# A change to a kernel

A Trainium2 kernel in raw Bass. Each change is traced through the code before it is run; then its result is given, and at the end why.

## The inputs

From the reference program:

~~~python
D_MODEL = 1024
BATCH = 1
SEQ = 256
DEPTH = 2
N_A_LAYERS = DEPTH // 2
N_B_LAYERS = DEPTH - N_A_LAYERS
POOL_WINDOWS = (2, 4, 8, 16)
N_POOL_GROUPS = len(POOL_WINDOWS)
POOL_GROUP = D_MODEL // N_POOL_GROUPS
N_HEADS = 16
QK_NOPE_DIM = 128
QK_ROPE_DIM = 64
QK_DIM = QK_NOPE_DIM + QK_ROPE_DIM
V_DIM = 128
Q_LORA_RANK = 256
KV_LORA_RANK = 128
ROPE_THETA = 10000.0
Q_BLOCK = 128
D_FF = 2816
RMS_EPS = 1e-6
N_EVEN = (DEPTH + 1) // 2
N_ODD = DEPTH // 2
N_NORMS = 6
D_FF_2 = ((8 * D_MODEL // 3 + 127) // 128) * 128
FFN_RES = 0.5
SB_HEADS = 8
SB_HEAD_DIM = 64
SB_WIDTH = SB_HEADS * SB_HEAD_DIM
SB_BLOCK = 128
CONV_CH = D_MODEL // 2
CONV_WIDTH = 31
EVEN_IN = 3 * SB_WIDTH + 2 * CONV_CH
EVEN_OUT = SB_WIDTH + CONV_CH
GLA_HEADS = 4
GLA_KEY = D_MODEL // 2
GLA_VAL = D_MODEL
GLA_DK = GLA_KEY // GLA_HEADS
GLA_DV = GLA_VAL // GLA_HEADS
GATE_RANK = 16
GATE_TAU = 16.0
GLA_CHUNK = 64
ODD_IN = 2 * GLA_KEY + 2 * GLA_VAL + GATE_RANK
NORM_EPS = 1e-6
def setup_inputs(seed=0):
    out = dict(first_inputs(seed))
    for name, value in second_inputs(seed + 1).items():
        if name != "x":
            out[name + "_2"] = value
    return out
def setup_inputs(seed=0):
    import zlib
    import numpy as np
    out = dict(_drawn_inputs(seed))
    spreads = {}
    factors = {'ffn_pre_norm': 2.786,
     'ffn_post_norm': 3.488,
     'kv_in_norm': 7.073,
     'ckv_norm': 7.119,
     'q_lora_norm': 8.0,
     'conv_ln_b_2': 3.471,
     'gla_b_gate_2': 8.0}
    for name, (base, spread) in spreads.items():
        noise = np.random.default_rng([zlib.crc32(name.encode()), seed]).standard_normal(out[name].shape)
        drawn = base * np.exp(spread * noise) if base else spread * noise
        out[name] = __import__('jax').numpy.asarray(drawn.astype(out[name].dtype))
    for name, factor in factors.items():
        out[name] = (out[name] * factor).astype(out[name].dtype)
    return out
~~~

## The kernel

This version passes the check below. Parts that the changes do not touch are left out, as marked.

~~~python
import concourse.bass as bass
from concourse import mybir
from contextlib import ExitStack
P = 128
TOKENS, D, F = 256, 1024, 2816
TT = TOKENS // P
KD = D // P
NF = F // P
HEADS, ROPE, NOPE = 16, 64, 128
GROUP = 4
SB_PAIRS = 4
CONV_W, CONV_TILES = 31, 4
POOL_REACH = 2 * P
GLA_HEADS, GLA_DV = 4, 256
LEVELS = 7
EPS = 1e-6
QK_SCALE = float(NOPE + ROPE) ** -0.5
STAGES = (("ffn", 0), ("pool", 0), ("ffn", 1), ("kv", 0), ("ffn", 2), ("mla", 0), ("ffn", 3), ("final", 0),
          ("ffn", 4), ("hyb", 0), ("ffn", 5), ("ffn", 6), ("gla", 0), ("ffn", 7))
A_TILES = {"ffn": NF, "pool": 1, "kv": 2, "mla": 13, "final": 0, "hyb": 14, "gla": 16}
B_TILES = {"ffn": NF, "mla": 4, "gla": 1}
PRE_GAINS = ("ffn0", "pool", "ffn1", "kv", "ffn2", "mla", "ffn3", "ffn4", "hyb", "ffn5", "ffn6", "gla", "ffn7")
COL = {name: KD * i for i, name in enumerate(PRE_GAINS)}
_at = KD * len(PRE_GAINS)
for _name, _n in (("ones", KD), ("ckv", 1), ("q_lora", 2), ("ln_g", 4), ("ln_b", 4), ("conv_b", 4),
                  ("conv_w", 4 * CONV_W), ("bias_row", 1)):
    COL[_name] = _at
    _at += _n
# ... lines 29 to 35 stand in the diff
        reuse = bool(plan) and plan[-1]["kind"] == "kv"
        late = kind == "ffn" and not reuse
        s = dict(at, kind=kind, i=i, name=name, second=second, reuse=reuse, late=late)
        pre = 0 if reuse else 2
        mid = {"kv": 2, "mla": 2, "hyb": 2, "gla": 8}.get(kind, 0)
        s["norm_mid"] = at["norm"] + pre
        s["norm_post"] = s["norm_mid"] + mid
        s["square_mid"] = at["square"] + pre * (1 if late else 2)
        s["square_post"] = s["square_mid"] + mid
        plan.append(s)
        at["a"] += A_TILES[kind]
        at["b"] += B_TILES.get(kind, 0)
# ... lines 48 to 53 stand in the diff
        at["y"] += kind not in ("kv", "final")
        at["scaled"] += kind != "final" and not reuse and not late
        at["deferred"] += late
    return plan, at
def build(nc, wa, wb, x, cols_in, rows_in, ident_in, trig_in, pool_in, penal_in, sb_in, gla_in, gate_in,
          out, stages=STAGES):
    f32, f32r = mybir.dt.float32, mybir.dt.float32r
    ALU, ACT, AX = mybir.AluOpType, mybir.ActivationFunctionType, mybir.AxisListType
# ... lines 62 to 68 stand in the diff
            return ctx.enter_context(nc.sbuf_tensor(name, shape, dt))
        def sem(name):
            return ctx.enter_context(nc.semaphore(name))
        rawA = [sb(f"rawA{i}", [P, 2048]) for i in range(2)]
# ... lines 73 to 79 left out
        xh = sb("xh", [P, KD, TOKENS], f32r)
        xl = sb("xl", [P, KD, TOKENS], f32r)
        act_s = sb("act_s", [P, 2, TOKENS])
# ... lines 83 to 86 left out
        cols = sb("cols", [P, NCOL])
        ident = sb("ident", [P, P])
        ident_r = sb("ident_r", [P, P], f32r)
        mask_r = sb("mask_r", [P, P], f32r)
        ms = sb("ms", [P, NORMS, 2])
        ms_eps = sb("ms_eps", [P, NORMS])
        rstd = sb("rstd", [P, NORMS])
# ... lines 94 to 96 left out
        ckvh = sb("ckvh", [P, TOKENS], f32r)
        ckvl = sb("ckvl", [P, TOKENS], f32r)
# ... lines 99 to 101 left out
        oh2 = sb("oh2", [P, 8, TOKENS], f32r)
        ol2 = sb("ol2", [P, 8, TOKENS], f32r)
        arena = sb("arena", [P, 15384])
        X = ctx.enter_context(nc.psum_tensor("X", [P, 4, 512], f32))
        Y = ctx.enter_context(nc.psum_tensor("Y", [P, 4, 512], f32))
        def y_tile(t):
            return Y[:, 2 * t:2 * t + 2, :].rearrange("p a b -> p (a b)")
        def x_tile(t):
            return X[:, 2 * t:2 * t + 2, :].rearrange("p a b -> p (a b)")
# ... lines 111 to 116 stand in the diff
            return X[:, k // 2, (k % 2) * TOKENS:(k % 2 + 1) * TOKENS]
        class Region:
            def __init__(self):
                self.at = 0
            def take(self, *shape):
# ... lines 122 to 124 left out
                a = arena[:, self.at:self.at + n]
# ... lines 126 to 140 left out
        kv_s = rg.take(2, P)
        kv_rot = rg.take(2, TOKENS)
        trig = arena[:, 14872:15384].rearrange("p (a b) -> p a b", b=TOKENS)
# ... lines 144 to 197 left out
        a_loaded = [sem(f"a_loaded{i}") for i in range(2)]
        b_loaded = [sem(f"b_loaded{i}") for i in range(2)]
        a_hi, a_lo, a_free = sem("a_hi"), sem("a_lo"), sem("a_free")
        head_loaded, head_hi, head_lo = sem("head_loaded"), sem("head_hi"), sem("head_lo")
        b_hi, b_lo, b_free = sem("b_hi"), sem("b_lo"), sem("b_free")
        x_loaded, const_loaded = [sem("x_loaded0"), sem("x_loaded1")], sem("const_loaded")
        phase_loaded = {k: sem(f"{k}_loaded") for k in ("pool", "mla", "hyb", "gla")}
# ... lines 205 to 211 stand in the diff
        vec_chain = sem("vec_chain")
        gate_psum, up_psum, silu_done = sem("gate_psum"), sem("up_psum"), sem("silu_done")
        prod_done, prod_hi, prod_lo = sem("prod_done"), sem("prod_hi"), sem("prod_lo")
        out_done = sem("out_done")
        kv_psum, kvs_done, ckv_t, ckv_hi, ckv_lo = (sem(n) for n in ("kv_psum", "kvs_done", "ckv_t", "ckv_hi", "ckv_lo"))
        k_rope_done, m_set = sem("k_rope_done"), sem("m_set")
        cq_psum, cqs_done, cq_t, cq_hi, cq_lo = (sem(n) for n in ("cq_psum", "cqs_done", "cq_t", "cq_hi", "cq_lo"))
        mproj_psum, mproj_free = sem("mproj_psum"), [sem("mproj_free0"), sem("mproj_free1")]
        mscore_psum, mmax_done, mexp_done, mp_done = (sem(n) for n in ("mscore_psum", "mmax_done", "mexp_done", "mp_done"))
        mp_t, mpt_done, mo_psum, mo_hi, mo_lo = (sem(n) for n in ("mp_t", "mpt_done", "mo_psum", "mo_hi", "mo_lo"))
        sg_psum, ssig_done, sgated, conv_done = (sem(n) for n in ("sg_psum", "ssig_done", "sgated", "conv_done"))
        sqk_psum, sqk_done, sv_psum, sv_done = (sem(n) for n in ("sqk_psum", "sqk_done", "sv_psum", "sv_done"))
        sz_psum, s_chain, sln_done, ssp_done = (sem(n) for n in ("sz_psum", "s_chain", "sln_done", "ssp_done"))
        sr_psum, sw_done, so_psum = (sem(n) for n in ("sr_psum", "sw_done", "so_psum"))
        smean_psum, scen_done, ssq_done = (sem(n) for n in ("smean_psum", "scen_done", "ssq_done"))
        srstd_psum, sxn_done, scs_done = (sem(n) for n in ("srstd_psum", "sxn_done", "scs_done"))
        s_zeroed = sem("s_zeroed")
        cat_hi, cat_lo = sem("cat_hi"), sem("cat_lo")
        gqk_psum, gqk_done, glr_psum, glr_done = (sem(n) for n in ("gqk_psum", "gqk_done", "glr_psum", "glr_done"))
        ggate_psum, g_chain, gln_done, ggl_done = (sem(n) for n in ("ggate_psum", "g_chain", "gln_done", "ggl_done"))
        ge_psum, gexp_done, gx_done, gs_psum, gsum_done = (sem(n) for n in ("ge_psum", "gexp_done", "gx_done", "gs_psum", "gsum_done"))
        gcross_psum, gcross_done, gv_psum, gv_done = (sem(n) for n in ("gcross_psum", "gcross_done", "gv_psum", "gv_done"))
        gr_gained, level_done, ggl_hi, ggl_lo = sem("gr_gained"), sem("level_done"), sem("ggl_hi"), sem("ggl_lo")
# ... lines 235 to 254 left out
        def wait_y(engine, s, t, half=1):
            engine.wait_ge(y_part, 4 * s["y"] + 2 * t + half + 1)
        def wait_h(engine, s, t, half=1):
# ... lines 258 to 263 left out
        def _(sp):
# ... lines 265 to 305 left out
            for t in range(TT):
                sp.wait_ge(h_done, 4 * (total["update"] - 1) + 2 * t + 2)
# ... lines 308 to 310 left out
        def _(pool):
# ... lines 312 to 315 left out
            def load_row(r):
# ... lines 317 to 319 left out
                if r >= 2:
                    before = [s for s in plan if s["name"] == ROW_USERS[r - 2]][0]
                    pool.wait_ge(h_done, 4 * before["update"] + 4)
                pool.dma_start(row_gain[r % 2][:, :], rows_in[r:r + 1, :].partition_broadcast(P)
                               ).then_inc(row_loaded[r % 2], 16)
            pool.wait_ge(a_hi, 1)
            load_row(0)
# ... lines 327 to 348 stand in the diff
                while pending:
                    load_row(pending.pop())
                for k in before_mixer:
                    if k not in kinds:
                        continue
                    pool.wait_ge(h_done, 4 * s["update"])
                    if k == "mla":
                        pool.dma_start(trig, trig_in).then_inc(phase_loaded[k], 16)
                        pool.dma_start(mask_r[:, :], penal_in).then_inc(phase_loaded[k], 16)
                        nc.gpsimd.tensor_copy(ident_r[:, :], ident[:, :]).then_inc(m_set, 1)
# ... lines 359 to 368 left out
                                       ).then_inc(phase_loaded[k], 16)
                if s["kind"] == "gla":
                    for t in range(TT):
                        pool.wait_ge(gr_done, t + 1)
# ... lines 373 to 382 stand in the diff
                        pending.append(r + 2)
        @block.scalar
        def _(act):
            warmed = []
# ... lines 387 to 390 left out
            def split_A(n, p, part=None):
                if isinstance(n, int) and n >= NA:
                    return
                if part != 1 or isinstance(n, int) and n == 0:
                    act.wait_ge(a_loaded[p], loads(n, p))
                    act.wait_ge(a_free, n + 1)
                cut = slice(0, 2 * D) if part is None else slice(D * part, D * part + D)
                ins = nc.scalar.activation(hiA[p][:, cut], rawA[p][:, cut], ACT.Copy)
                if part != 0:
                    ins.then_inc(a_hi, 1)
            def split_B(n, p):
                act.wait_ge(b_loaded[p], loads(n, p))
                act.wait_ge(b_free, n + 1)
                nc.scalar.activation(hiB[p][:, :], rawB[p][:, :], ACT.Copy).then_inc(b_hi, 1)
            def mean_square(n, src, junk, scale, part=0):
                nc.scalar.activation(junk, src, ACT.Square, scale=scale,
                                     accum_out=ms[:, n, part:part + 1]).then_inc(ms_done, 1)
            def norm_in(s):
                if not s["reuse"]:
                    for t in range(TT):
                        for half in range(2):
                            wait_h(act, s, t, half)
# ... lines 413 to 422 stand in the diff
                    for half in range(2):
                        wait_y(act, s, t, half)
                        if t:
                            act.wait_ge(ms_done, s["square_post"] + half + 1)
                        junk = (act_s, act_h)[half].rearrange("p a b -> p (a b)")
                        mean_square(s["norm_post"] + t, Y[:, 2 * t + half, :], junk, D ** -0.5, half)
            def ffn(s):
                a, b, e = s["a"], s["b"], NF * s["ffn"]
                warm(ACT.Silu)
                if a == 0:
# ... lines 433 to 442 stand in the diff
                split_B(b, b % 2)
                def step(f, p, first=False, last=False):
                    if first:
                        split_A(a + 2, a % 2, 0)
                        if s["late"]:
                            act.wait_ge(root_psum, s["deferred"] + 1)
                            nc.scalar.activation(root, Y[:, 0, 0:TOKENS], ACT.Copy).then_inc(root_done, 1)
# ... lines 450 to 452 left out
                    if s["late"]:
                        act.wait_ge(gate_scaled, NF * s["deferred"] + 1 + f)
                        nc.scalar.activation(act_s[:, p, :], act_s[:, p, :], ACT.Silu).then_inc(silu_done, 1)
                    else:
                        act.wait_ge(gate_psum, e + 1 + f)
                        nc.scalar.activation(act_s[:, p, :], X[:, 2 * p, 0:TOKENS], ACT.Silu).then_inc(silu_done, 1)
                    act.wait_ge(prod_done, e + 1 + f)
                    nc.scalar.activation(act_hh[:, p, :], act_h[:, p, :], ACT.Copy).then_inc(prod_hi, 1)
# ... lines 461 to 468 left out
                step(NF - 1, 1, last=True)
                if s["second"]:
                    norm_out(s)
            def pooling(s):
                norm_in(s)
                xt_hi(s, "pool")
                split_A(s["a"] + 1, (s["a"] + 1) % 2)
            def latent(s):
# ... lines 477 to 489 stand in the diff
                xt_hi(s, "mla")
                split_A(a + 1, (a + 1) % 2)
                split_B(b, b % 2)
                def values(g):
                    for t in range(TT):
                        act.wait_ge(mproj_psum, 8 * g + 1 + t)
                        nc.scalar.activation(m_v[:, g % 2, t, :], X[:, t, :], ACT.Copy
# ... lines 497 to 501 left out
                for k in range(2):
                    act.wait_ge(cq_t, k + 1)
                    nc.scalar.activation(cqh[:, k, :], X[:, 2 + k, 0:TOKENS], ACT.Copy,
                                         scale=cols[:, COL["q_lora"] + k:COL["q_lora"] + k + 1]).then_inc(cq_hi, 1)
# ... lines 506 to 642 left out
            def gla(s):
# ... lines 644 to 661 left out
                for t in range(TT):
                    act.wait_ge(ggate_psum, t + 1)
                    sl = slice(512 * t, 512 * t + 512)
                    nc.scalar.activation(g_abs[:, sl], Y[:, 1 + t, :], ACT.Abs).then_inc(g_chain, 1)
                for t in range(TT):
                    sl = slice(512 * t, 512 * t + 512)
# ... lines 668 to 670 left out
                for t in range(TT):
                    sl = slice(512 * t, 512 * t + 512)
# ... lines 673 to 710 left out
                    mean_square(s["norm_mid"] + c, y_tile(t)[:, GLA_DV * i:GLA_DV * (i + 1)],
                                act_s[:, c % 2, :], GLA_DV ** -0.5)
# ... lines 713 to 740 left out
        def _(dve):
            chain = [0]
            def link(ins, now=True):
                chain[0] += 1
                ins.then_inc(vec_chain, 1)
                if now:
                    dve.wait_ge(vec_chain, chain[0])
            def split_A(n, p):
                if isinstance(n, int) and n >= NA:
                    return
                dve.wait_ge(a_hi, n + 1)
                nc.vector.tensor_tensor(loA[p][:, :], rawA[p][:, :], hiA[p][:, :].bitcast(f32),
                                        ALU.subtract).then_inc(a_lo, 1)
            def split_B(n, p):
                dve.wait_ge(b_hi, n + 1)
                nc.vector.tensor_tensor(loB[p][:, :], rawB[p][:, :], hiB[p][:, :].bitcast(f32),
                                        ALU.subtract).then_inc(b_lo, 1)
            def add_eps(n, square, halves=True):
                dve.wait_ge(ms_done, square)
                nc.vector.tensor_scalar(ms_eps[:, n:n + 1], ms[:, n, 0:1], ms[:, n, 1:2] if halves else EPS,
                                        EPS if halves else None, ALU.add, *([ALU.add] if halves else [])
                                        ).then_inc(eps_done, 1)
            def norm_in(s, dst=None, src=None):
                for t in range(TT):
                    add_eps(s["norm"] + t, s["square"] + 2 * t + 2)
                for t in range(TT):
                    n = s["norm"] + t
                    dve.wait_ge(rstd_done, n + 1)
                    nc.vector.tensor_scalar((dst or diag)(t), src(t) if src else ident[:, :], rstd[:, n:n + 1],
                                            None, ALU.mult).then_inc(diag_done, 1)
# ... lines 771 to 778 stand in the diff
                dve.wait_ge(row_loaded[r % 2], 16 * (r // 2 + 1))
                return row_gain[r % 2]
            def update(s, factor):
                if not s["second"]:
                    for t in range(TT):
                        for half in range(2):
                            cut = HALF[half]
                            wait_y(dve, s, t, half)
                            nc.vector.scalar_tensor_tensor(h[:, t, cut], Y[:, 2 * t + half, :], factor, h[:, t, cut],
                                                           ALU.mult, ALU.add).then_inc(h_done, 1)
                    return
                gain = wait_row(s)
                chain0 = chain[0]
                def weighted(t, half):
                    cut = HALF[half]
                    dve.wait_ge(ms_done, s["square_post"] + 2 * t + half + 1)
                    link(nc.vector.scalar_tensor_tensor(xs[:, t, cut], Y[:, 2 * t + half, :], factor, gain[:, cut],
                                                        ALU.mult, ALU.mult), now=False)
                def add(t, half):
                    cut, n = HALF[half], s["norm_post"] + t
                    dve.wait_ge(vec_chain, chain0 + 2 * t + half + 1)
                    dve.wait_ge(rstd_done, n + 1)
                    nc.vector.scalar_tensor_tensor(h[:, t, cut], xs[:, t, cut], rstd[:, n:n + 1], h[:, t, cut],
                                                   ALU.mult, ALU.add).then_inc(h_done, 1)
                weighted(0, 0)
                weighted(0, 1)
                add(0, 0)
                weighted(1, 0)
                add(0, 1)
                weighted(1, 1)
                add(1, 0)
                add(1, 1)
            def ffn(s):
                a, b, e = s["a"], s["b"], NF * s["ffn"]
                if a == 0:
# ... lines 814 to 825 stand in the diff
                def step(f, p, first=False, last=False):
                    split_B(b + f, (b + p) % 2)
                    up = X[:, 2 * p + 1, 0:TOKENS]
                    if s["late"]:
                        if first:
                            dve.wait_ge(root_done, s["deferred"] + 1)
                        dve.wait_ge(gate_psum, e + 1 + f)
                        nc.vector.tensor_tensor(act_s[:, p, :], X[:, 2 * p, 0:TOKENS], root, ALU.mult
                                                ).then_inc(gate_scaled, 1)
                        dve.wait_ge(up_psum, e + 1 + f)
                        nc.vector.tensor_tensor(act_h[:, p, :], up, root, ALU.mult).then_inc(up_scaled, 1)
                        dve.wait_ge(up_scaled, NF * s["deferred"] + 1 + f)
                        up = act_h[:, p, :]
                    dve.wait_ge(silu_done, e + 1 + f)
                    dve.wait_ge(up_psum, e + 1 + f)
# ... lines 841 to 843 left out
                    nc.vector.tensor_tensor(act_hl[:, p, :], act_h[:, p, :], act_hh[:, p, :].bitcast(f32),
                                            ALU.subtract).then_inc(prod_lo, 1)
# ... lines 846 to 855 left out
            def pooling(s):
# ... lines 857 to 860 left out
                gain = wait_row(s)
                for t in range(TT):
                    for half in range(2):
# ... lines 864 to 866 left out
                        nc.vector.tensor_tensor(h[:, t, cut], xs[:, t, cut], h[:, t, cut], ALU.add).then_inc(h_done, 1)
            def final(s):
                gain = wait_row(s)
                for t in range(TT):
                    n = s["norm"] + t
                    add_eps(n, s["square"] + 2 * t + 2)
                    dve.wait_ge(rstd_done, n + 1)
                    for half in range(2):
                        cut = HALF[half]
                        nc.vector.scalar_tensor_tensor(h[:, t, cut], h[:, t, cut], rstd[:, n:n + 1], gain[:, cut],
                                                       ALU.mult, ALU.mult).then_inc(h_done, 1)
            def rotate(out_ap, straight, swapped, tmp, done):
                chain[0] += 2
                nc.vector.tensor_tensor(tmp[:, 0, :], straight, trig[:, 0, :], ALU.mult).then_inc(vec_chain, 1)
                nc.vector.tensor_tensor(tmp[:, 1, :], swapped, trig[:, 1, :], ALU.mult).then_inc(vec_chain, 1)
                dve.wait_ge(vec_chain, chain[0])
                nc.vector.tensor_tensor(out_ap, tmp[:, 0, :], tmp[:, 1, :], ALU.add).then_inc(done, 1)
            def latent(s):
# ... lines 885 to 911 stand in the diff
                xt_lo(s, "mla")
                split_A(a + 1, (a + 1) % 2)
                split_B(b, b % 2)
                for t in range(TT):
                    n = s["norm_mid"] + t
                    add_eps(n, s["square_mid"] + t + 1, halves=False)
                    dve.wait_ge(rstd_done, n + 1)
                    nc.vector.tensor_scalar(cq_s[:, t, :], Y[:, 2 + t, 0:2 * P], rstd[:, n:n + 1], None, ALU.mult
# ... lines 920 to 1058 left out
            def gla(s):
# ... lines 1060 to 1080 left out
                        add_eps(s["norm_mid"] + c, s["square_mid"] + c + 1, halves=False)
                def head_out(lo, hi):
                    for c in range(lo, hi):
                        i, t = GLA_ORDER[c]
                        n = s["norm_mid"] + c
                        sl = slice(GLA_DV * i, GLA_DV * (i + 1))
# ... lines 1087 to 1130 left out
            for s in plan:
                {"ffn": ffn, "pool": pooling, "kv": latent, "mla": mla, "final": final, "hyb": hyb,
                 "gla": gla}[s["kind"]](s)
        @block.tensor
        def _(pe):
            owed = []
            def say(ins):
                if owed:
                    ins.then_inc(owed.pop(0), 1)
# ... lines 1140 to 1160 stand in the diff
                        wait_h(pe, s, t, 1)
                    if s["late"]:
                        if k == 0:
                            wait_h(pe, s, t, 0)
                        ins = nc.tensor.transpose(dst, src, ident[:, :])
                    else:
                        ins = nc.tensor.matmul(dst, src, diag(t), start=True, stop=True)
                    if k == 0:
                        say(ins)
                    if t == TT - 1:
                        ins.then_inc(xt_psum, 1)
            def wait_x(s, k=KD - 1):
                pe.wait_ge(xl_done, KD * s["xt"] + k + 1)
            def wait_A(n):
                pe.wait_ge(a_lo, n + 1)
            def column_block(n, j, width, out_ap):
                wh = bank_view(hiA[n % 2], width, KD, P)
                wl = bank_view(loA[n % 2], width, KD, P)
# ... lines 1179 to 1185 stand in the diff
                for j, dst in enumerate((out_ap, other_ap)):
                    if n or j:
                        wait_A(n)
                    wh, wl = bank_view(hiA[n % 2], 2, KD, P), bank_view(loA[n % 2], 2, KD, P)
# ... lines 1190 to 1198 stand in the diff
                wl = bank_view(loA[n % 2], rows, width)
                for t in range(TT):
                    for half in range(width // 512):
                        if t and half and last_half:
                            last_half()
                        for r in range(rows):
                            ah, al = act_of(k0 + r)
                            sl = slice(512 * half, 512 * half + 512)
                            ins = by_tokens(dst(t, half), ah[:, P * t:P * t + P], al[:, P * t:P * t + P],
# ... lines 1208 to 1210 left out
                    if t == 0 and between:
                        between()
# ... lines 1213 to 1215 left out
                    ins.then_inc(a_free, 1)
            def x_of(k):
                return xh[:, k, :], xl[:, k, :]
            def y_half(t, half):
# ... lines 1220 to 1226 stand in the diff
                    for k in range(KD):
# ... lines 1228 to 1234 stand in the diff
                        n = s["norm"] + t
                        pe.wait_ge(rstd_done, n + 1)
                        ins = mm(Y[:, 0, P * t:P * t + P], rstd[:, n:n + 1].broadcast_to([P, P]), ident[:, :],
                                 start=True, stop=True)
# ... lines 1239 to 1246 left out
                def down_half(p, t, half, first=False, last=False):
                    pb = (b + p) % 2
                    sl = slice(512 * half, 512 * half + 512)
                    return by_tokens(y_half(t, half), act_hh[:, p, P * t:P * t + P],
                                     act_hl[:, p, P * t:P * t + P], hiB[pb][:, sl], loB[pb][:, sl], first, last)
                def down(f, p, first=False):
                    pe.wait_ge(b_lo, b + 1 + f)
                    pe.wait_ge(prod_lo, e + 1 + f)
                    for t in range(TT):
# ... lines 1256 to 1264 stand in the diff
                    down(2 * j - 1, 1)
                    gate_up(2 * j + 1, 1)
                    down(2 * j, 0)
                gate_up(NF - 2, 0)
# ... lines 1269 to 1277 left out
                for half in range(2):
                    down_half(1, 0, half, last=True).then_inc(y_part, 1)
                down_half(0, 1, 1).then_inc(b_free, 1)
                for half in range(2):
                    down_half(1, 1, half, last=True).then_inc(y_part, 1)
                owed.append(b_free)
            def pooling(s):
                for k in range(KD):
                    if k == 0:
                        pe.wait_ge(diag_done, 2 * s["scaled"] + 2)
# ... lines 1288 to 1295 left out
                wh = bank_view(hiA[n % 2], 4, 2, 256)
                wl = bank_view(loA[n % 2], 4, 2, 256)
                for t in range(TT):
                    for g in range(4):
                        for r in range(2):
                            ah, al = x_of(2 * g + r)
# ... lines 1302 to 1307 left out
            def latent(s):
                transposes(s, 0)
                transposes(s, 1)
                for j in range(2):
                    n = s["a"] + j
                    wait_A(n)
                    wh = bank_view(hiA[n % 2], 4, 512)
                    wl = bank_view(loA[n % 2], 4, 512)
                    for t in range(TT):
                        for r in range(4):
                            k = 4 * j + r
# ... lines 1319 to 1343 stand in the diff
                transposes(s, 1)
                def bank(g, c):
                    if 4 * g + c // 2:
                        pe.wait_ge(mproj_free[c % 2], 4 * g + c // 2)
# ... lines 1348 to 1356 left out
                wh, wl = bank_view(hiA[a % 2], KD, 256), bank_view(loA[a % 2], KD, 256)
                for t in range(TT):
                    for k in range(KD):
                        if t == 0:
                            wait_x(s, k)
                        ah, al = x_of(k)
# ... lines 1363 to 1366 left out
                pe.wait_ge(k_rope_done, 2)
# ... lines 1368 to 1406 left out
                def scores(i):
# ... lines 1408 to 1414 left out
                    for t in range(TT):
                        keys = P * (t + 1)
                        dst = X[:, 2 + i % 2, P * t:P * t + keys]
# ... lines 1418 to 1430 left out
                def weigh(i):
# ... lines 1432 to 1437 left out
                    dst = Y[:, 2 + i % 2, 0:TOKENS]
# ... lines 1439 to 1457 left out
            def hyb(s):
# ... lines 1459 to 1468 left out
                def values(n, j, between=None):
                    wait_A(n)
                    wh, wl = bank_view(hiA[n % 2], 4, 512), bank_view(loA[n % 2], 4, 512)
                    for t in range(TT):
                        for r in range(4):
                            ah, al = x_of(4 * j + r)
# ... lines 1475 to 1507 left out
                def weigh(i):
# ... lines 1509 to 1512 left out
                    dst = Y[r, 2 + p % 2, 0:TOKENS]
# ... lines 1514 to 1557 left out
                for j in range(4):
# ... lines 1559 to 1562 left out
                    row_tile(a + 10 + j, 2 * j, 2, D, x_of, y_half, j == 0, j == 3, marks=j == 3,
                             between=(last_pairs, means, None, None)[j])
                    if j == 1:
                        variances()
            def gla(s):
# ... lines 1568 to 1579 left out
                wh, wl = bank_view(hiB[b % 2], KD, P), bank_view(loB[b % 2], KD, P)
# ... lines 1581 to 1591 left out
                def value_tile(n, j, mark):
                    wait_A(n)
                    wh, wl = bank_view(hiA[n % 2], 2, D), bank_view(loA[n % 2], 2, D)
                    for t in range(TT):
                        for half in range(2):
                            for r in range(2):
                                ah, al = x_of(2 * j + r)
                                sl = slice(512 * half, 512 * half + 512)
# ... lines 1600 to 1616 left out
                def head_products(c):
                    i, t = GLA_ORDER[c]
                    sl = slice(GLA_DV * i, GLA_DV * (i + 1))
# ... lines 1620 to 1686 left out
def shape_constants():
    import numpy as np
    i = np.arange(P)
    ident = np.eye(P, dtype=np.float32)
# ... lines 1691 to 1694 left out
    trig = np.stack([np.concatenate([c, c, c, c]), np.concatenate([-s, s, -s, s])], 1).astype(np.float32)
# ... lines 1696 to 1703 left out
    before = (i[:, None] < i[None, :]).astype(np.float32)
# ... lines 1705 to 1721 left out
def lay_out(w):
# ... lines 1723 to 1736 left out
    for kind, i in STAGES:
# ... lines 1738 to 1788 left out
    cols = np.concatenate([col(v) for v in pre] + [np.ones((P, KD), np.float32), col(w["ckv_norm"]),
# ... lines 1790 to 1795 left out
    ident, trig, pool, causal, sbc, gla = shape_constants()
    return dict(wa=wa, wb=wb, x=w["x"].reshape(TT, P, D), cols=cols, rows=rows, ident=ident, trig=trig, pool=pool,
                causal=causal, sb=sbc, gla=gla, gate=gate)
# ... lines 1799 to 1811 left out
~~~

## The check

Each version is built for the chip and then run in the instruction-level simulator with its race detector on. The run must end, and the outputs must be finite and agree with the reference within bounds. A version can fail by a data race, a semaphore race, a deadlock, NaN or inf, wrong values, a read of memory that it has not written, or a refusal by the build. The simulator fills memory that was never written with NaN and refuses most reads of bytes that still belong to an earlier tile.

## Change 1, to the kernel above

~~~diff
--- before.py
+++ after.py
@@ -29,7 +29,7 @@
 NCOL = _at
 ROW_USERS = ("pool", "final", "ffn4", "hyb", "ffn5", "ffn6", "gla", "ffn7")
 def stage_plan(stages):
-    plan, at = [], dict(a=0, b=0, update=0, norm=0, square=0, xt=0, ffn=0, row=0, y=0, scaled=0, deferred=0)
+    plan, at = [], dict(a=0, b=0, update=0, norm=0, square=0, xt=0, ffn=0, row=0, y=0, scaled=0, deferred=0, turned=0)
     for kind, i in stages:
         name = kind + str(i) if kind == "ffn" else kind
         second = kind in ("hyb", "gla") or (kind == "ffn" and i >= 4)
@@ -48,6 +48,7 @@
         at["norm"] += pre + mid + (2 if second else 0)
         at["square"] = s["square_post"] + (4 if second else 0)
         at["xt"] += kind != "final"
+        at["turned"] += kind != "final" and not reuse
         at["ffn"] += kind == "ffn"
         at["row"] += name in ROW_USERS
         at["update"] += kind != "kv"
@@ -62,7 +63,6 @@
     plan, total = stage_plan(stages)
     NA, NB, NORMS = total["a"], total["b"], total["norm"]
     kinds = [s["kind"] for s in plan]
-    KV_SCALED = plan[kinds.index("kv")]["scaled"]
     ctx = ExitStack()
     with ctx:
         def sb(name, shape, dt=f32):
@@ -111,6 +111,10 @@
         def x_slot(k):
             bank = (X[:, 0, :], Y[:, 0, :], X[:, 1, :], Y[:, 1, :], X[:, 2, :], X[:, 3, :], X[:, 2, :], X[:, 3, :])[k]
             return bank[:, TOKENS * (k // 6):TOKENS * (k // 6 + 1)]
+        def tokens_h(s):
+            return oh2 if s["reuse"] else xh
+        def tokens_l(s):
+            return ol2 if s["reuse"] else xl
         def diag(t):
             return xs[:, t, 0:P]
         def x_pair(k):
@@ -205,7 +209,7 @@
         row_loaded = [sem("row_loaded0"), sem("row_loaded1")]
         half_set = sem("half_set")
         ms_done, eps_done, rstd_done = sem("ms_done"), sem("eps_done"), sem("rstd_done")
-        post_eps = sem("post_eps")
+        sum_eps = sem("sum_eps")
         diag_done, xt_psum, xh_done, xl_done = sem("diag_done"), sem("xt_psum"), sem("xh_done"), sem("xl_done")
         y_part, h_done = sem("y_part"), sem("h_done")
         root_psum, root_done, gate_scaled, up_scaled = (sem(n) for n in ("root_psum", "root_done", "gate_scaled", "up_scaled"))
@@ -327,22 +331,28 @@
             if "pool" in kinds:
                 pool.dma_start(pool_c, pool_in).then_inc(phase_loaded["pool"], 16)
             load_row(1)
-            pending, eps_taken, post_taken = [], [0], [0]
+            pending, eps_taken, sums_taken = [], [0], [0]
             for s in plan:
                 def power(n):
                     nc.gpsimd.tensor_tensor(rstd[:, n:n + 1], ms_eps[:, n:n + 1], minus_half[:, :],
                                             ALU.pow).then_inc(rstd_done, 1)
+                def whole_power(n, square):
+                    sums_taken[0] += 1
+                    pool.wait_ge(ms_done, square)
+                    nc.gpsimd.tensor_scalar(ms_eps[:, n:n + 1], ms[:, n, 0:1], EPS, None, ALU.add).then_inc(sum_eps, 1)
+                    pool.wait_ge(sum_eps, sums_taken[0])
+                    power(n)
                 def powers(lo, hi):
                     for n in range(lo, hi):
                         eps_taken[0] += 1
                         pool.wait_ge(eps_done, eps_taken[0])
                         power(n)
-                def post_power(n, square):
-                    post_taken[0] += 1
+                def sum_power(n, square):
+                    sums_taken[0] += 1
                     pool.wait_ge(ms_done, square)
                     nc.gpsimd.tensor_scalar(ms_eps[:, n:n + 1], ms[:, n, 0:1], ms[:, n, 1:2], EPS, ALU.add, ALU.add
-                                            ).then_inc(post_eps, 1)
-                    pool.wait_ge(post_eps, post_taken[0])
+                                            ).then_inc(sum_eps, 1)
+                    pool.wait_ge(sum_eps, sums_taken[0])
                     power(n)
                 before_mixer = {"ffn1": ("mla",), "final": ("hyb",), "ffn5": ("gla",)}.get(s["name"], ())
                 powers(s["norm"], s["norm_mid"])
@@ -373,10 +383,14 @@
                         r4 = g_r[:, t, :].rearrange("p (a b) -> p a b", b=GLA_DV)
                         nc.gpsimd.tensor_tensor(r4, r4, g_ng.unsqueeze(1).broadcast_to([P, GLA_HEADS, GLA_DV]),
                                                 ALU.mult).then_inc(gr_gained, 1)
-                powers(s["norm_mid"], s["norm_post"])
+                if s["kind"] == "kv":
+                    for t in range(TT):
+                        whole_power(s["norm_mid"] + t, s["square_mid"] + t + 1)
+                else:
+                    powers(s["norm_mid"], s["norm_post"])
                 if s["second"]:
                     for t in range(TT):
-                        post_power(s["norm_post"] + t, s["square_post"] + 2 * t + 2)
+                        sum_power(s["norm_post"] + t, s["square_post"] + 2 * t + 2)
                 if s["name"] in ROW_USERS:
                     r = ROW_USERS.index(s["name"])
                     if r + 2 < len(ROW_USERS):
@@ -413,10 +427,14 @@
                             mean_square(s["norm"] + t, h[:, t, HALF[half]], Y[:, 2 * t + half, :], D ** -0.5, half)
             def xt_hi(s, gain):
                 for k in range(KD):
-                    act.wait_ge(xt_psum, KD * s["xt"] + (k + 1 if k < 4 else KD))
+                    if s["reuse"]:
+                        if k == 0:
+                            act.wait_ge(xl_done, KD * s["xt"])
+                    else:
+                        act.wait_ge(xt_psum, KD * s["turned"] + (k + 1 if k < 4 else KD))
                     if k >= 6:
                         act.wait_ge(xl_done, KD * s["xt"] + k - 1)
-                    nc.scalar.activation(xh[:, k, :], x_slot(k), ACT.Copy,
+                    nc.scalar.activation(tokens_h(s)[:, k, :], x_slot(k), ACT.Copy,
                                          scale=cols[:, COL[gain] + k:COL[gain] + k + 1]).then_inc(xh_done, 1)
             def norm_out(s):
                 for t in range(TT):
@@ -433,10 +451,15 @@
                     act.wait_ge(head_loaded, 16)
                     act.wait_ge(a_free, 1)
                     nc.scalar.activation(hiA[0][:, 0:D], rawA[0][:, 0:D], ACT.Copy).then_inc(head_hi, 1)
-                xt_hi(s, s["name"])
+                if s["reuse"]:
+                    latent_squares(plan[plan.index(s) - 1])
+                else:
+                    xt_hi(s, s["name"])
                 if a == 0:
                     split_A(0, 0, 1)
                 split_A(a + 1, (a + 1) % 2)
+                if s["reuse"]:
+                    latent_hi()
                 if s["late"]:
                     for t in range(TT):
                         mean_square(s["norm"] + t, h[:, t, :], xs[:, t, :], D ** -0.5)
@@ -477,13 +500,16 @@
                 norm_in(s)
                 xt_hi(s, "kv")
                 split_A(s["a"] + 1, (s["a"] + 1) % 2)
-                for t in range(TT):
-                    act.wait_ge(kv_psum, t + 1)
-                    mean_square(s["norm_mid"] + t, Y[:, 2 + t, 0:P], X[:, t, 0:P], P ** -0.5)
+                xt_hi(plan[plan.index(s) + 1], "ffn2")
+                split_A(s["a"] + 2, (s["a"] + 2) % 2)
+            def latent_squares(s):
+                act.wait_ge(kv_psum, TT)
+                for t in range(TT):
+                    mean_square(s["norm_mid"] + t, Y[:, 2, P * t:P * t + P], act_s[:, t, 0:P], P ** -0.5)
+            def latent_hi():
                 act.wait_ge(ckv_t, 1)
-                nc.scalar.activation(ckvh[:, :], X[:, 2, 0:TOKENS], ACT.Copy,
+                nc.scalar.activation(ckvh[:, :], Y[:, 0, 0:TOKENS], ACT.Copy,
                                      scale=cols[:, COL["ckv"]:COL["ckv"] + 1]).then_inc(ckv_hi, 1)
-                split_A(s["a"] + 2, (s["a"] + 2) % 2)
             def mla(s):
                 a, b = s["a"], s["b"]
                 norm_in(s)
@@ -771,8 +797,9 @@
             def xt_lo(s, gain):
                 for k in range(KD):
                     dve.wait_ge(xh_done, KD * s["xt"] + k + 1)
-                    nc.vector.scalar_tensor_tensor(xl[:, k, :], x_slot(k), cols[:, COL[gain] + k:COL[gain] + k + 1],
-                                                   xh[:, k, :].bitcast(f32), ALU.mult, ALU.subtract
+                    nc.vector.scalar_tensor_tensor(tokens_l(s)[:, k, :], x_slot(k),
+                                                   cols[:, COL[gain] + k:COL[gain] + k + 1],
+                                                   tokens_h(s)[:, k, :].bitcast(f32), ALU.mult, ALU.subtract
                                                    ).then_inc(xl_done, 1)
             def wait_row(s):
                 r = ROW_USERS.index(s["name"])
@@ -814,12 +841,17 @@
                     dve.wait_ge(head_hi, 1)
                     nc.vector.tensor_tensor(loA[0][:, 0:D], rawA[0][:, 0:D], hiA[0][:, 0:D].bitcast(f32), ALU.subtract
                                             ).then_inc(head_lo, 1)
-                xt_lo(s, s["name"])
+                if s["reuse"]:
+                    latent_tail(plan[plan.index(s) - 1])
+                else:
+                    xt_lo(s, s["name"])
                 if a == 0:
                     dve.wait_ge(a_hi, 1)
                     nc.vector.tensor_tensor(loA[0][:, D:2 * D], rawA[0][:, D:2 * D],
                                             hiA[0][:, D:2 * D].bitcast(f32), ALU.subtract).then_inc(a_lo, 1)
                 split_A(a + 1, (a + 1) % 2)
+                if s["reuse"]:
+                    latent_lo()
                 if s["late"]:
                     for t in range(TT):
                         add_eps(s["norm"] + t, s["square"] + t + 1, halves=False)
@@ -885,27 +917,30 @@
                 norm_in(s)
                 xt_lo(s, "kv")
                 split_A(s["a"] + 1, (s["a"] + 1) % 2)
-                for t in range(TT):
-                    n = s["norm_mid"] + t
-                    add_eps(n, s["square_mid"] + t + 1, halves=False)
-                    dve.wait_ge(rstd_done, n + 1)
-                    nc.vector.tensor_scalar(kv_s[:, t, :], Y[:, 2 + t, 0:P], rstd[:, n:n + 1], None, ALU.mult
-                                            ).then_inc(kvs_done, 1)
+                xt_lo(plan[plan.index(s) + 1], "ffn2")
+                split_A(s["a"] + 2, (s["a"] + 2) % 2)
+            def latent_tail(s):
                 dve.wait_ge(phase_loaded["mla"], 32)
                 dve.wait_ge(kv_psum, 3)
                 chain[0] += 2
-                nc.vector.tensor_tensor(kv_rot[:, 0, :], Y[:, 0, 0:TOKENS], trig[:, 0, :], ALU.mult).then_inc(vec_chain, 1)
-                nc.vector.tensor_tensor(kv_rot[:, 1, :], Y[:, 1, 0:TOKENS], trig[:, 1, :], ALU.mult).then_inc(vec_chain, 1)
+                nc.vector.tensor_tensor(kv_rot[:, 0, :], Y[:, 3, 0:TOKENS], trig[:, 0, :], ALU.mult).then_inc(vec_chain, 1)
+                nc.vector.tensor_tensor(kv_rot[:, 1, :], Y[:, 3, TOKENS:512], trig[:, 1, :], ALU.mult).then_inc(vec_chain, 1)
+                for t in range(TT):
+                    n = s["norm_mid"] + t
+                    dve.wait_ge(ms_done, s["square_mid"] + TT)
+                    dve.wait_ge(rstd_done, n + 1)
+                    nc.vector.tensor_scalar(kv_s[:, t, :], Y[:, 2, P * t:P * t + P], rstd[:, n:n + 1], None, ALU.mult
+                                            ).then_inc(kvs_done, 1)
                 dve.wait_ge(vec_chain, chain[0])
                 dve.wait_ge(m_set, 2)
                 for r in range(2):
                     rows = slice(64 * r, 64 * r + 64)
                     nc.vector.tensor_tensor(k_rope[rows, r, :], kv_rot[rows, 0, :], kv_rot[rows, 1, :], ALU.add
                                             ).then_inc(k_rope_done, 1)
+            def latent_lo():
                 dve.wait_ge(ckv_hi, 1)
-                nc.vector.scalar_tensor_tensor(ckvl[:, :], X[:, 2, 0:TOKENS], cols[:, COL["ckv"]:COL["ckv"] + 1],
+                nc.vector.scalar_tensor_tensor(ckvl[:, :], Y[:, 0, 0:TOKENS], cols[:, COL["ckv"]:COL["ckv"] + 1],
                                                ckvh[:, :].bitcast(f32), ALU.mult, ALU.subtract).then_inc(ckv_lo, 1)
-                split_A(s["a"] + 2, (s["a"] + 2) % 2)
             def mla(s):
                 a, b = s["a"], s["b"]
                 norm_in(s)
@@ -1140,21 +1175,17 @@
                 return ins
             def mm(*args, **kw):
                 return say(nc.tensor.matmul(*args, **kw))
-            def by_weights(out_ap, wh, wl, k, first, last):
-                mm(out_ap, wh, xh[:, k, :], start=first, stop=False)
-                mm(out_ap, wh, xl[:, k, :], start=False, stop=False)
-                return mm(out_ap, wl, xh[:, k, :], start=False, stop=last)
+            def by_weights(out_ap, wh, wl, k, first, last, th=xh, tl=xl):
+                mm(out_ap, wh, th[:, k, :], start=first, stop=False)
+                mm(out_ap, wh, tl[:, k, :], start=False, stop=False)
+                return mm(out_ap, wl, th[:, k, :], start=False, stop=last)
             def by_tokens(out_ap, ah, al, wh, wl, first, last):
                 mm(out_ap, ah, wh, start=first, stop=False)
                 mm(out_ap, ah, wl, start=False, stop=False)
                 return mm(out_ap, al, wh, start=False, stop=last)
             def transposes(s, t):
-                if s["reuse"] and t == 0:
-                    pe.wait_ge(ckv_lo, 1)
-                    pe.wait_ge(k_rope_done, 2)
-                first = KV_SCALED if s["reuse"] else s["scaled"]
                 if not s["late"]:
-                    pe.wait_ge(diag_done, 2 * first + t + 1)
+                    pe.wait_ge(diag_done, 2 * s["scaled"] + t + 1)
                 for k in range(KD):
                     dst, src = x_slot(k)[:, P * t:P * t + P], h[:, t, P * k:P * k + P]
                     if k == 3 and s["late"]:
@@ -1179,7 +1210,7 @@
                 for k in range(KD):
                     ins = by_weights(out_ap, wh[:, j, k, :], wl[:, j, k, :], k, k == 0, k == KD - 1)
                 return ins
-            def first_block(s, out_ap, other_ap, done, other_done):
+            def first_block(s, out_ap, other_ap, done, other_done, between=None):
                 n = s["a"]
                 if n == 0:
                     pe.wait_ge(head_lo, 1)
@@ -1190,9 +1221,12 @@
                     for k in range(KD):
                         if j == 0:
                             wait_x(s, k)
-                        ins = by_weights(dst, wh[:, j, k, :], wl[:, j, k, :], k, k == 0, k == KD - 1)
+                        ins = by_weights(dst, wh[:, j, k, :], wl[:, j, k, :], k, k == 0, k == KD - 1,
+                                         tokens_h(s), tokens_l(s))
                     if j or done:
                         ins.then_inc(other_done if j else done, 1)
+                    if j == 0 and between:
+                        between()
                 owed.append(a_free)
             def row_tile(n, k0, rows, width, act_of, dst, first, last, marks=False, between=None, last_half=None):
                 wh = bank_view(hiA[n % 2], rows, width)
@@ -1220,7 +1254,14 @@
                 return Y[:, 2 * t + half, :]
             def ffn(s):
                 a, b, e = s["a"], s["b"], NF * s["ffn"]
-                transposes(s, 0)
+                def latent_turned():
+                    for t in range(TT):
+                        pe.wait_ge(kvs_done, t + 1)
+                        ins = nc.tensor.transpose(Y[:, 0, P * t:P * t + P], kv_s[:, t, :], ident[:, :])
+                    ins.then_inc(ckv_t, 1)
+                if not s["reuse"]:
+                    transposes(s, 0)
+                    transposes(s, 1)
                 def block_of(f, p, j, between=None):
                     pa = (a + p) % 2
                     wh, wl = bank_view(hiA[pa], 2, KD, P), bank_view(loA[pa], 2, KD, P)
@@ -1228,7 +1269,7 @@
                         if k == 5 and between:
                             between()
                         ins = by_weights(X[:, 2 * p + j, 0:TOKENS], wh[:, j, k, :], wl[:, j, k, :], k,
-                                         k == 0, k == KD - 1)
+                                         k == 0, k == KD - 1, tokens_h(s), tokens_l(s))
                     ins.then_inc((gate_psum, up_psum)[j], 1)
                 def roots():
                     for t in range(TT):
@@ -1256,9 +1297,12 @@
                         for half in range(2):
                             ins = down_half(p, t, half, first)
                     ins.then_inc(b_free, 1)
-                transposes(s, 1)
-                first_block(s, X[:, 0, 0:TOKENS], X[:, 1, 0:TOKENS], gate_psum, up_psum)
+                first_block(s, X[:, 0, 0:TOKENS], X[:, 1, 0:TOKENS], gate_psum, up_psum,
+                            latent_turned if s["reuse"] else None)
                 gate_up(1, 1, fresh=True)
+                if s["reuse"]:
+                    pe.wait_ge(ckv_lo, 1)
+                    pe.wait_ge(k_rope_done, 2)
                 down(0, 0, first=True)
                 with pe.Fori(1, NF // 2 - 1) as j:
                     gate_up(2 * j, 0)
@@ -1319,25 +1363,19 @@
                             if t == 0:
                                 wait_x(s, k)
                             ah, al = x_of(k)
-                            ins = by_tokens(Y[:, 2 + t, 0:P], ah[:, P * t:P * t + P], al[:, P * t:P * t + P],
-                                            wh[:, r, 0:P], wl[:, r, 0:P], k == 0, k == KD - 1)
+                            ins = by_tokens(Y[:, 2, P * t:P * t + P], ah[:, P * t:P * t + P], al[:, P * t:P * t + P],
+                                            wh[:, r, 0:P], wl[:, r, 0:P], k == 0 and t == 0, k == KD - 1 and t == 1)
                         if j == 1:
                             ins.then_inc(kv_psum, 1)
                     for q in range(2):
                         for r in range(4):
                             k = 4 * j + r
                             sl = slice(P + P * q, 2 * P + P * q)
-                            ins = by_weights(Y[:, q, 0:TOKENS], wh[:, r, sl], wl[:, r, sl], k,
-                                             k == 0, k == KD - 1)
+                            ins = by_weights(Y[:, 3, TOKENS * q:TOKENS * q + TOKENS], wh[:, r, sl], wl[:, r, sl], k,
+                                             k == 0 and q == 0, k == KD - 1 and q == 1)
                     if j == 1:
                         ins.then_inc(kv_psum, 1)
                     owed.append(a_free)
-                for t in range(TT):
-                    pe.wait_ge(kvs_done, t + 1)
-                    ins = nc.tensor.transpose(X[:, 2, P * t:P * t + P], kv_s[:, t, :], ident[:, :])
-                    if t == 0:
-                        say(ins)
-                ins.then_inc(ckv_t, 1)
             def mla(s):
                 a, b = s["a"], s["b"]
                 transposes(s, 0)
~~~

### Trace

**1. Hunks in order.**
- Plan: new count `turned`, excluding `final` and reuse stages. `KV_SCALED` goes.
- `tokens_h`/`tokens_l`: `oh2`/`ol2` for the reuse stage, which is ffn2 alone.
- `post_eps` becomes `sum_eps`.
- Pool: `whole_power` makes the kv mid norms' `ms_eps` and `rstd`.
- ACT and DVE: `xt_hi`/`xt_lo` for ffn2 run inside `latent`. The kv tail moves into ffn2 as `latent_squares`, `latent_hi`, `latent_tail` and `latent_lo`.
- PE: ffn2 no longer calls `transposes`. `first_block` takes `between` = `latent_turned`, writing Y bank 0. `down` is preceded by waits on `ckv_lo` and `k_rope_done`.
- PE `latent`: both latent halves in Y bank 2, both rope halves in Y bank 3, with changed start flags.

**2. Are the slots intact for the second pass?** `x_slot` covers X0, Y0, X1, Y1, X2, X3, X2, X3. The kv projection now writes `Y[:, 2, ...]` and `Y[:, 3, ...]` only. No slot is overwritten, and kv does not change `h`, so slots hold the normalised tokens that ffn2 needs with its own gain.

**3. Counts of `xt_psum`, `xh_done`, `xl_done`.** If kv has xt = x and turned = u, ffn2 has xt = x+1, and mla has xt = x+2 and turned = u+1. ffn2 does not call `transposes`, so mla's first wait, 8(u+1)+1, matches the increments. ffn2 still makes 8 `xh_done` and 8 `xl_done`, so `KD * s["xt"]` holds for both. For ffn2, k=0 waits `xl_done >= 8(x+1)`, all kv lows.

**4. Do ACT and DVE meet in a bank in the second pass?** High k may run beside low k-1, and up to k=5 beside any earlier low. For k=1..5 the banks differ. At k=6 (X2), ACT waits 8(x+1)+5, so low 4 in X2 is done; low 5 is in X3. At k=7 (X3) it waits +6, low 5 done, and low 6 is in X2. No shared bank remains, and PE is in Y2/Y3 meanwhile.

**5. Accumulation in Y2.** Order for j=0: t=0 with k=0..3, then t=1 with k=0..3; then the rope; then j=1 with k=4..7. Start is `k == 0 and t == 0`. A second start at t=1 would wipe t=0's bits, but it is not given. The first start clears the whole bank over all four quadrants, so t=1's first product finds clear bits in columns 128..255 and overwrites; later ones add, as the Trainium skill's PSUM page states for groups on disjoint columns. In Y3, q=0 and q=1 follow the same pattern on columns 0..255 and 256..511. Older junk left there by `norm_in` does not enter the sums.

**6. Does PE overwrite slots too early in ffn2?** `first_block` j=0 writes X0 after `wait_x(s, 0)`, which is ffn2's low 0, the last reader of X0. The k loop ends with `wait_x(s, 7)`, so all slots are free before `latent_turned` writes Y0, j=1 writes X1 and `gate_up(1, 1)` writes X2/X3.

**7. Readers of Y2 and Y3.** `latent_squares` waits `kv_psum >= 2`, i.e. both t; the third increment belongs to Y3, a different bank. DVE reads Y3 after `kv_psum >= 3`. Would DVE's read of Y2 coincide with ACT's? `dve.wait_ge(ms_done, s["square_mid"] + TT)` covers both squares. Closed.

**8. Y0 and `down`.** ACT reads Y0 after `ckv_t`, and DVE after `ckv_hi`. `down` writes all Y banks: Y0 is covered by `ckv_lo`, Y3 by `k_rope_done >= 2` (behind the `vec_chain` wait), Y2 by the two `kvs_done` waits, Y1 by step 6.

**9. Junk `act_s`.** `latent_squares` writes `act_s[:, t, 0:P]`, and Silu later writes the same bytes. The `gate_psum` wait alone would not order them. In between ACT executes `act.wait_ge(ckv_t, 1)`, which follows `kvs_done`, which follows the DVE wait on both `ms_done`. The two writes are ordered. Earlier DVE readers in ffn1 are behind ACT's `prod_done` waits and the updates of `h` that kv's `norm_in` awaits.

**10. Pool.** ms count: kv adds 4, then 2 from `latent_squares`; `whole_power` waits square_mid+1 and +2, matching. DVE no longer raises `eps_done` for kv's mids, and Pool no longer counts them in `eps_taken`. `sums_taken` is shared by both helpers on one queue, so `sum_eps` is exact, and its wait closes the write of `ms_eps` before the power. `rstd_done` stays in n order. The operands are SBUF, legal for GpSimd. EPS is added once, with mean scale P**-0.5 per square, as before.

**11. Is there a cycle?** PE in ffn2: block j=0, then waits `kvs_done`. DVE: `xt_lo`, `split_A(a+2)`, `latent_tail` needing `kv_psum` 3, `rstd_done`, `m_set`. Pool needs `ms_done`; ACT's squares need `kv_psum` 2. None needs ffn2's PE work. ACT's next `split_A(a'+1)` needs the free owed by kv's second tile. The removed transposes used to pay it with `say(ins)`; now the first product of `first_block` pays, before any `kvs_done` wait. That product needs `wait_A` and `wait_x(s, 0)`, both produced by ACT and DVE while still in `latent`. Then `latent_hi` waits `ckv_t`, and DVE does `split_A(a'+1)` before `latent_lo`, so j=1 and `gate_up` are fed. `down` waits `ckv_lo`, which needs nothing later. `split_A(a+2)` needs tile a's free, paid by the j=1 projection. No cycle.

**12. Token buffers.** PE still reads `xh`/`xl` for kv while ffn2's tokens are made; these go to `oh2`/`ol2`, so nothing is overwritten. Both `first_block` and `block_of` pass `tokens_h(s), tokens_l(s)`. All eight k are written before reading under `wait_x`. mla's later writes to `oh2` follow PE products issued after ffn2's, and matmuls complete in order. Parts of `gate_up` and of mla's output lines are left out; nothing printed there reads `xh` for ffn2. Types match `xh`/`xl` (f32r).

**13. Arena.** `kv_s`, `kv_rot` and `trig` live into early ffn2. The mla constants are loaded at ffn1, and no printed load before mla's own phase hits them. PE waits on `kvs_done` and `k_rope_done` before `down`, so their use ends well before mla.

**14. Weighing.** No fault was found. The riskiest access is `latent_turned` writing Y0 between the gate and up blocks, closed by `wait_x(s, k)` up to k=7 and by `ckv_lo` before `down`. Next comes the shared bank Y2, closed by the single start and the `ms_done` wait. The residual risk is in left-out lines. The forecast is a pass.

Verdict before the run: it passes the check (chance of passing: 87 in 100).

### Result

The version passed the check.

## Why change 1 passed

A near version failed with a data race:

~~~text
PsumBankConflict: PSUM bank conflict (core 0): Activation READ(Y) and the earlier PE WRITE(Y) both use PSUM bank 6, partitions 0-31, and nothing orders them: the earlier instruction is PE instruction #2828 and engine Activation is only synchronized with PE instructions through #2816.
Prior Instruction I-5610 :  PE Matmult out=[dt.float32@Y_set+1152:[[2048, 128], [1, 128]]] in=[dt.float32r@hiA0_set+1536:[[2048, 128], [1, 128]], dt.float32r@xl_set+1920:[[2048, 128], [1, 128]]] start_tensor_calc=False stop_tensor_calc=True tile_size=(128, 128) tile_position=(0, 0)  update:S[kv_psum]++1
[cut]
~~~

From that version to this one:

~~~diff
--- before.py
+++ after.py
@@ -504,6 +504,6 @@
                 split_A(s["a"] + 2, (s["a"] + 2) % 2)
             def latent_squares(s):
-                for t in range(TT):
-                    act.wait_ge(kv_psum, t + 1)
+                act.wait_ge(kv_psum, TT)
+                for t in range(TT):
                     mean_square(s["norm_mid"] + t, Y[:, 2, P * t:P * t + P], act_s[:, t, 0:P], P ** -0.5)
             def latent_hi():
@@ -928,4 +928,5 @@
                 for t in range(TT):
                     n = s["norm_mid"] + t
+                    dve.wait_ge(ms_done, s["square_mid"] + TT)
                     dve.wait_ge(rstd_done, n + 1)
                     nc.vector.tensor_scalar(kv_s[:, t, :], Y[:, 2, P * t:P * t + P], rstd[:, n:n + 1], None, ALU.mult
~~~

The easiest break was Y bank 2. The change puts both latent halves there: PE writes `Y[:, 2, P * t:P * t + P]` for t=0 and then t=1, where each half previously had its own bank. The PSUM skill page says engines must be kept apart by bank and quadrant, not by address, so disjoint columns do not help. In the j=1 pass `kv_psum` rises once after each half; at value 1, PE may still be writing the other half.

The passing version has `act.wait_ge(kv_psum, TT)` before either square. The near version waited `t + 1`. Its message shows exactly this: an Activation read of bank 6 (Y bank 2) against PE #2828, with Activation synchronized only through #2816. The gap of 12 is four `r` trips of three products, the t=1 half. The PE output at `Y_set+1152` is 2 × 512 + 128, that half's columns.

The second differing line, `dve.wait_ge(ms_done, s["square_mid"] + TT)`, keeps DVE's first scaling off the bank while ACT squares t=1. Without it, `rstd_done` for t=0 implies only one square. That pair is likely a conflict too, but the message does not name it: not run.

On a chip. No chip run of this version is shown, and a pass in the simulator leaves that open.

The trace in hindsight. The forecast was right. Step 7 decided it: both halves are awaited through `kv_psum >= 2`, and `square_mid + TT` separates DVE from ACT in the same bank. The near version's message confirms the PE and ACT half of that step. One side remark is wrong, though it does not change the forecast. Step 13 says that the use of `kv_s`, `kv_rot` and `trig` ends well before mla, but the printed `rotate`, which the kv tail does not call, also reads `trig`, so for `trig` that does not follow. Step 14 ranks Y0 above Y2, though the near run broke in Y2; its summary of Y2 names the start flag and `ms_done` without the `kv_psum` wait that step 7 had given.

Step 12 on later writers of `oh2` and step 13 on the arena rested partly on left-out lines. The pass settles, for the simulator, the open doubts about those lines, the counts of step 3 and the freedom from deadlock in step 11.

To carry over. When a change packs outputs that had separate PSUM banks into the same quadrants of one bank, check that each reader is ordered against every write to the whole bank (it waits for the last one, or the later write waits for it), and that readers on two engines are ordered, not merely that its own columns are ready.
